# Two-layer modulated SwiGLU, Hyena and attention network over prompt and sample tokens

A Trainium2 kernel in Tile, and a series of changes to it. Each change is traced through the code, then its result is given.

The kernel runs six parts over 768 tokens, 512 of a prompt and 256 of a sample: each of two layers has a SwiGLU part, a mixer of Hyena convolution and masked attention, and a second SwiGLU part. Activations lie feature-major in SBUF; `pe` multiplies operands split into high and low F32R halves into eight PSUM banks, and `act` and `vec` evacuate the results, which they and `gp` normalise and split again. Most of the modulation coefficients are built in `mods[l]` by `ada_steps` generators queued in `background` and advanced between pieces of matrix work. Working tiles share tags with fixed slot counts, such as ten of `slot_s`, seven of `slot_r` and six of `slot_t`, and the residual stream is parked in DRAM in `x_spill`. Semaphores generated from the recorded tile accesses order the engines and the DMA queues.

## The inputs

The reference program's inputs, by name, type and shape:

~~~text
x_prompt: float32 [1, 512, 1024]
x_sample: float32 [1, 256, 1024]
c_prompt: float32 [1, 1024]
c_sample: float32 [1, 1024]
ada_w: float32 [2, 1024, 9216]
ada_b: float32 [2, 9216]
ffn1_wi: float32 [2, 1024, 5632]
ffn1_wo: float32 [2, 2816, 1024]
ffn2_wi: float32 [2, 1024, 5632]
ffn2_wo: float32 [2, 2816, 1024]
ln_g: float32 [2, 3, 1024]
ln_b: float32 [2, 3, 1024]
w_in: float32 [2, 1024, 2304]
w_out: float32 [2, 1024, 1024]
sink: float32 [2, 8]
grp_norm_g: float32 [2, 1024]
hy_conv_w: float32 [2, 3, 1536]
hy_conv_b: float32 [2, 1536]
hy_w1: float32 [2, 33, 64]
hy_b1: float32 [2, 64]
hy_w2: float32 [2, 64, 64]
hy_b2: float32 [2, 64]
hy_w3: float32 [2, 64, 64]
hy_b3: float32 [2, 64]
hy_w4: float32 [2, 64, 1024]
hy_freq: float32 [2, 64]
hy_decay: float32 [2, 2, 512]
hy_bias: float32 [2, 512]
~~~

## The kernel

This version passes the check below. Parts that the changes do not touch are left out, as marked.

~~~python
import math
from contextlib import ExitStack
import numpy as np
import concourse.bass as bass
import concourse.tile as tile
from concourse import mybir
from concourse.masks import make_identity
from concourse._compat import with_exitstack
F32 = mybir.dt.float32
F32R = mybir.dt.float32r
AF = mybir.ActivationFunctionType
ALU = mybir.AluOpType
AX = mybir.AxisListType
P = 128
D = 1024
ND = D // P
LP, LS = 512, 256
T = LP + LS
NF = 22
DEPTH = 2
NH = 8
HD = 64
ALPHA = float((2 * DEPTH) ** 0.25)
LN_EPS = 1e-5
RMS_EPS = 1e-6
SEQ = (slice(0, LP), slice(LP, T), slice(0, LP // 2), slice(LP // 2, LP))
SLEN = (LP, LS, LP // 2, LP // 2)
SOFF = (0, LP, 0, LP // 2)
NTOK = (LP // P, LS // P, LP // P // 2, LP // P // 2)
OF = (0, 1, 0, 0)
CHUNKS = ((0, 1, 2, 3), (4, 5, 6, 7), (8, 9, 10, 11), (12, 13, 14, 15), (16, 17, 18), (19, 20, 21))
UNTIL = tuple(c[-1] + 2 for c in CHUNKS[:-2]) + (NF, NF)
MAGIC = 12582912.0
TWO_PI_HI = 6.28125
TWO_PI_LO = 2.0 * math.pi - TWO_PI_HI
NEG = -1.0e30
class _View:
    def __init__(self, key):
        self.key = key
    def __getitem__(self, _):
        return self
    def __getattr__(self, _):
        return lambda *a, **k: self
class _Engine:
    def __init__(self, mem, real):
        self._mem, self._real = mem, real
# ... lines 47 to 56 left out
class _Memory:
    def __init__(self, nc, tc, ctx, sizes, last):
        self.real, self.sizes, self.clock, self.n, self.last = nc is not None, sizes, 0, 0, last
        if self.real:
            self.pool = ctx.enter_context(tc.tile_pool(name="main", bufs=1, reuse_waits="tile"))
            self.psum = ctx.enter_context(tc.tile_pool(name="psum", bufs=1, space=bass.MemoryType.PSUM,
                                                   reuse_waits="tile"))
            self.dram_pool = ctx.enter_context(tc.tile_pool(name="dram", bufs=1, space=bass.MemoryType.DRAM))
            self.slots = {tag: [[0, i, ""] for i in range(count)] for tag, count in sizes.items()}
    def engine(self, real):
        return _Engine(self, real)
    def alloc(self, tag, shape, dtype):
# ... lines 69 to 81 left out
        return pool.tile([P] + shape, dtype, name=f"{name}_{key}", tag=name)[:]
    def const(self, name, shape, dtype=F32):
        if not self.real:
            return _View(None)
        return self.pool.tile([P] + shape, dtype, tag=name, name=name)[:]
    def dram(self, name, shape):
        return self.dram_pool.tile(shape, F32, name=name) if self.real else _View(None)
SLOTS = {"slot_s": 10, "slot_w": 6, "slot_r": 7, "slot_t": 6, "bank": 8, "tiny": 12}
NHEAD = 3
HT = T // 2
# ... lines 92 to 120 left out
def _program(mem, nc, x_in, c_col, c_row, w_units, ada_nat, ada_t, ada_b, ln_p, conv_p, sink_in, grp_in,
# ... lines 122 to 124 left out
    def slot_s(shape, dtype=F32):
        return mem.alloc("slot_s", shape, dtype)
    def slot_w(shape, dtype=F32R):
        return mem.alloc("slot_w", shape, dtype)
    def slot_r(shape, dtype=F32):
        return mem.alloc("slot_r", shape, dtype)
    slot_q = slot_r
    def slot_t(shape, dtype=F32):
        return mem.alloc("slot_t", shape, dtype)
    def bank(dtype=F32):
        return mem.alloc("bank", [512], dtype)
    def tiny(shape):
        return mem.alloc("tiny", shape, F32)
    const = mem.const
    def f32(ap):
        return ap.bitcast(F32)
    def tt(out, a, b, op, eng=vec):
        eng.tensor_tensor(out=out, in0=a, in1=b, op=op)
    def ts(out, a, s1, s2=None, op0=ALU.mult, op1=ALU.add, eng=vec):
        if s2 is None:
            eng.tensor_scalar(out=out, in0=a, scalar1=s1, scalar2=None, op0=op0)
        else:
            eng.tensor_scalar(out=out, in0=a, scalar1=s1, scalar2=s2, op0=op0, op1=op1)
    def stt(out, a, s, b, op0, op1):
        vec.scalar_tensor_tensor(out=out, in0=a, scalar=s, in1=b, op0=op0, op1=op1)
    def acopy(out, a):
        act.activation(out=out, in_=a, func=AF.Copy)
    def affine(out, a, scale, bias):
        act.activation(out=out, in_=a, func=AF.Identity, scale=scale, bias=bias)
    def mm(out, lhsT, rhs, start, stop, **more):
        pe.matmul(out, lhsT, rhs, start=start, stop=stop, **more)
# ... lines 156 to 197 left out
    def blk(w, part, b):
        return w[:, part, b * P:(b + 1) * P]
# ... lines 200 to 208 left out
    def drain():
        while background:
            pump(1)
    class Feat:
        def __init__(self, dtype=F32):
            self.dtype, self.t = dtype, {}
        def more(self, i):
            self.t[i] = slot_s([4, T], self.dtype)
            return self.t[i]
        def __call__(self, d, cols):
            if d // 4 not in self.t:
                self.more(d // 4)
            return self.t[d // 4][:, d % 4, cols]
    def new_h():
        return Feat(F32R), Feat(F32R)
# ... lines 224 to 228 left out
    def reduce_tok(out, b, nt):
        vec.tensor_reduce(out=out, in_=b[:, :nt * P].rearrange("p (t c) -> p t c", c=P), axis=AX.X, op=ALU.add)
    def spread(col_ap, nt):
# ... lines 232 to 234 left out
        return b
    def split_to(hi, lo, src):
        acopy(hi, src)
        tt(lo, src, f32(hi), ALU.subtract)
    class Norm:
        def __init__(self, x, l, which, coef, nxt):
# ... lines 241 to 243 left out
            self.Q = slot_t([T])
            self.r, self.mr, self.sq, self.waiting = {}, {}, None, []
        def plain(self, d, s, ps):
            x = self.x(d, SEQ[s])
            stt(x, ps, self.coef[:, d, OF[s]:OF[s] + 1], x, ALU.mult, ALU.add)
        def add(self, d, s, ps):
# ... lines 250 to 255 left out
            else:
# ... lines 257 to 259 left out
                self.sq = (d, s, sq)
        def squares(self):
            if self.sq is not None:
                d, s, sq = self.sq
                q = self.Q[:, SEQ[s]]
                tt(q, q, sq, ALU.add, eng=vec if s or d % 2 else gp)
                self.sq = None
# ... lines 267 to 283 left out
        def bcast(self, s):
            nt = NTOK[s]
            self.r[s] = spread(self.r[s], nt)
            self.mr[s] = spread(self.mr[s], nt)
        def result(self, s, d):
# ... lines 289 to 293 left out
            sp.dma_start(y_out[:, d, c], x)
        def apply(self, s, d):
            n, c = SLEN[s], SEQ[s]
            x, t = self.x(d, c), slot_t([n])
            tt(t, x, self.r[s][:, :n], ALU.mult)
            if len(self.waiting) > 1:
                self.low()
            tt(t, t, self.mr[s][:, :n], ALU.subtract)
            ts(x, t, lnp[:, self.l, self.which, 0, d:d + 1], lnp[:, self.l, self.which, 1, d:d + 1], eng=gp)
            hh, hl, G, B = self.nxt
            v = t if self.full is None else self.full(d, c)
            affine(hh(d, c), t, G[:, d, s:s + 1], B[:, d, s:s + 1])
            affine(v, t, G[:, d, s:s + 1], B[:, d, s:s + 1])
            self.waiting.append((hl(d, c), hh(d, c), v))
# ... lines 308 to 311 left out
    def coef_of(l, mod, c0):
        c = tiny([ND, 2])
        ts(c, mods[l][:, mod], c0, c0)
        return c
    def modul(l, mod, ln):
        G = tiny([ND, 2])
        B = tiny([ND, 2])
# ... lines 319 to 336 left out
        def __init__(self, hh, hl, done):
            self.hh, self.hl, self.done = hh, hl, done
        def k(self, outs, w, k):
            mm3(outs, w, k, lambda s: self.hh(k, SEQ[s]), lambda s: self.hl(k, SEQ[s]), k == 0, k == ND - 1)
        def unit(self, i):
            w = w_take()
            bp, bs = bank(), bank()
            for out in ((bp[:, :LP], 0), (bs[:, :LS], 1)):
                for k in range(ND):
                    self.k([out], w, k)
            w_ahead(2)
            self.done(i, 0, bp[:, :LP])
            self.done(i, 1, bs[:, :LS])
        def early(self):
            pass
# ... lines 352 to 381 left out
        def __init__(self, rs):
            self.rs, self.n, self.ws = rs, len(rs), []
            self.hooks, self.begun, self.room, self.ahead = {}, {}, 6, 2
# ... lines 385 to 427 left out
    def final(os, norm, proj, n_head, after=None):
        sample_out(os, norm)
        o = os[-1]
        n_units = sum(o.n for o in os)
        when = (0, 2, 3) if n_units > 4 else (1, 3, 4)
        for d in range(ND):
            bp, more = o.place(0, d)
            for i, part in enumerate(os):
                part.d([(bp, 0)], d, more=more or i > 0, less=part is not o)
            w_ahead(min(4, 6 - n_units + sum((d + 1) * part.n // 8 for part in os)))
            if d == when[0]:
                norm.stats(1)
            if d == when[1]:
                norm.bcast(1)
            for i in range(2 * (d - when[2]), 2 * (d - when[2]) + 2):
                if 0 <= i < ND:
                    norm.apply(1, i)
            norm.add(d, 0, bp)
        for i in range(2 * (ND - when[2]), ND):
            norm.apply(1, i)
        norm.low()
        norm.low()
        norm.squares()
        w_ahead(6)
        def hook(i):
            if i == 0:
                norm.stats(0)
            elif i == 2:
                norm.bcast(0)
                for d in range(ND):
                    norm.apply(0, d)
                norm.low()
                norm.low()
                after()
            if i == 0:
                proj.early()
        proj.head(n_head, hook)
# ... lines 465 to 486 left out
    def swiglu(x, hh, hl, l, which):
# ... lines 488 to 506 left out
        proj.fast, proj.early, proj.mid, proj.late = fast, fast.early, fast.mid, fast.late
        def rest(end):
            coef = None
            os = []
# ... lines 511 to 536 left out
    class Fast:
        def __init__(self, hh, hl, place, a_of, which):
# ... lines 539 to 541 left out
            self.left = (lambda: None,) * 3
        def full(self, d, cols):
            if not self.f:
                self.f["low"] = slot_s([4, T])
# ... lines 546 to 548 left out
        def joined(self, d):
            al = slice(0, T)
            tt(self.full(d, al), f32(self.hh(d, al)), f32(self.hl(d, al)), ALU.add)
        def early(self):
            self.load(NHEAD, slot_r)
        def mid(self):
            for d in range(4):
                self.mixed(d)
# ... lines 557 to 627 left out
        def prep_d(self, j):
            return self.one(j, "v4", self.vs.pop(j)[:, 3], slot_r([2, 512], F32R))
# ... lines 630 to 667 left out
            def gate():
                tt(sg[:, 1], st["b2"], sg[:, 1], ALU.add)
                act.activation(out=sg[:, 1], in_=sg[:, 1], func=AF.Silu)
            def up():
                stt(sg[:, 1], st["u"], -1.0, sg[:, 1], ALU.mult, ALU.mult)
            def split():
                a = self.a_of(j)
                split_to(a[:, 0], a[:, 1], sg.rearrange("p a b -> p (a b)"))
            return gate, up, split
        def period(self, before_chunk):
# ... lines 678 to 729 left out
            self.j = n
    def load_cb(cb):
        for s in range(2):
            sp.dma_start(cb[s], c_row[s:s + 1, :].to_broadcast([P, D]))
    def ada_steps(l, tiles, base, cb, fresh=True):
        raws = {}
        def load(i):
            if i < len(tiles):
                raws[i] = slot_q([D])
                sp.dma_start(raws[i], ada_t[base + i])
        load(0)
        load(1)
        for t in cb if fresh else ():
            act.activation(out=t, in_=t, func=AF.Silu)
        flat = mods[l][:].rearrange("p m d s -> p (m d) s")
        for i, n in enumerate(tiles):
            raw = raws.pop(i)
            junk = slot_t([D], mybir.dt.bfloat16)
            for s in range(2):
                vec.tensor_tensor_reduce(out=junk, in0=raw, in1=cb[s], scale=1.0, scalar=0.0, op0=ALU.mult,
                                         op1=ALU.add, accum_out=flat[:, n, s:s + 1])
            load(i + 2)
            if n % ND == ND - 1:
                m = n // ND
                ab = tiny([ND])
                sp.dma_start(ab, ada_b[:, l, m * ND:(m + 1) * ND])
                tt(mods[l][:, m], mods[l][:, m], ab[:].unsqueeze(2).to_broadcast([P, ND, 2]), ALU.add)
            yield
# ... lines 758 to 803 left out
    def load_dft(table, n=2):
        t = slot_w([2, 2, n, 256])
        gp.dma_start(t, table)
        return t
    g_main = mem.dram("g_main", [DEPTH, 2, P, 3072])
    g_samp = mem.dram("g_samp", [DEPTH, 2, P, 1024])
    class Filters:
# ... lines 811 to 823 left out
        def window(self, t):
            act.activation(out=wins[:, t % 2], in_=self.dec, func=AF.Exp, scale=tneg[:, t:t + 1])
# ... lines 826 to 846 left out
        def flush(self):
            if self.late is not None:
# ... lines 849 to 851 left out
                for dr in range(2):
                    tt(self.at(dr, 1, t), vs[dr], f32(self.at(dr, 0, t)), ALU.subtract, eng=gp if dr else vec)
                self.late = None
        def trans(self, b, dr, ri, ft, tok):
            for kt in range(2):
                m_h, m_l = (dfw[:, i, ri, kt, ft * P:(ft + 1) * P] for i in range(2))
                h, lo = self.at(dr, 0, tok + kt), self.at(dr, 1, tok + kt)
                mm(b, m_h, h, kt == 0, False)
                mm(b, m_h, lo, False, False)
                mm(b, m_l, h, False, kt == 1)
        def put(self, fn, ft, g, ri):
            for hf in range(2):
                fn(self.gst[hf][:, ft, g, ri, :], slice(hf * 256, (hf + 1) * 256))
        def spectra(self, ft, side=lambda: None):
            if ft == 0:
# ... lines 867 to 869 left out
            for dr in range(2):
                pair = None if self.spare else slot_q([2, 512])
                for ri in range(2):
                    b = bank()
                    self.trans(b, dr, ri, ft, 0)
                    v = slot_t([512]) if self.spare else pair[:, ri]
                    acopy(v, b)
                    base.append(v)
                    side()
            c0, s0, e0, h0 = base
            self.put(lambda o, c: tt(o, c0[:, c], e0[:, c], ALU.add, eng=gp), ft, 0, 0)
            self.put(lambda o, c: tt(o, h0[:, c], s0[:, c], ALU.subtract, eng=gp), ft, 0, 1)
            for dr, ri, v, sg, op, g in ((0, 0, s0, 0, ALU.add, 1), (0, 1, c0, 0, ALU.subtract, 1),
                                         (1, 0, h0, 0, ALU.add, 2), (1, 1, e0, 1, ALU.add, 2)):
                b = bank()
                self.trans(b, dr, ri, ft, 2)
                self.put(lambda o, c: stt(o, v[:, c], sgn[:, sg:sg + 1], b[:, c], ALU.mult, op), ft, g, ri)
                side()
            for ri in range(2):
                b = bank()
                self.trans(b, ri, ri, ft, 4)
                acopy(self.gss[:, :, ft, ri, :], b.rearrange("p (a c) -> p a c", c=256))
            if ft == 1:
                for hf in range(2):
# ... lines 894 to 918 left out
    for i in range(2):
        sp.dma_start(x.more(i), x_in[:, 4 * i:4 * i + 4, :])
    bt = bank()
    ams = []
    def mods_part(i):
        if i < 4:
            ams.append(slot_t([512]))
            acopy(ams[i][:2], pa[i][:2, :512])
        i -= 1
        am = ams[i] if i >= 0 else None
# ... lines 929 to 931 left out
    def sides(*fs):
        it = iter(fs)
        return lambda: next(it)()
    def skip():
        pass
# ... lines 937 to 943 left out
    G, B = modul(0, 0, None)
# ... lines 945 to 949 left out
    def first_h(d):
        for c, s in ((SEQ[0], 0), (SEQ[1], 1)):
            affine(h[0](d, c), x(d, c), G[:, d, s:s + 1], B[:, d, s:s + 1])
            v = slot_t([SLEN[s]])
            if s:
                affine(v, x(d, c), G[:, d, s:s + 1], B[:, d, s:s + 1])
            else:
                ts(v, x(d, c), G[:, d, s:s + 1], B[:, d, s:s + 1])
            tt(h[1](d, c), v, f32(h[0](d, c)), ALU.subtract, eng=vec if s else gp)
    hs = [lambda d=d: first_h(d) for d in range(ND)]
    filt[1].spectra(0, sides(hs[0], hs[1], hs[2], skip, hs[3], skip, hs[4], skip))
    w_load(3)
    filt[1].spectra(1, sides(hs[5], hs[6], hs[7], skip, skip, skip, skip, lambda: w_ahead(2)))
    cb = [slot_q([D]) for _ in range(2)]
    load_cb(cb)
    x_spill = mem.dram("x_spill", [P, ND, T])
    gp.dma_start(x_spill, x_in)
    def mixer(l, x_prev, hh, hl):
        ct, pm, uts, x0 = {}, {}, {}, []
        def conv(i, s, ps, dst):
            cp = convp[:, l, i]
            n = SLEN[s]
            affine(dst, ps, cp[:, 1:2], cp[:, 3:4])
            stt(dst[:, 1:], ps[:, :n - 1], cp[:, 0:1], dst[:, 1:], ALU.mult, ALU.add)
            stt(dst[:, :n - 1], ps[:, 1:], cp[:, 2:3], dst[:, :n - 1], ALU.mult, ALU.add)
        def piece(i, s):
            if i < 4:
                if s == 0:
                    return slot_t([LP])
                if i % 3 == 0:
                    ct["pack"] = slot_t([3, LS])
                return ct["pack"][:, i % 3]
# ... lines 982 to 984 left out
        def done(i, s, ps):
            if i < 4 and s == 1:
                if i == 0:
                    ct["z"] = slot_q([4, LS])
                acopy(ct["z"][:, i], ps)
                return
            if i < 4 and s == 0 and ct["z"] is not None:
                z, ct["z"] = ct["z"], None
                for j in range(4):
                    hyena_in(j, 1, z[:, j])
            hyena_in(i, s, ps)
        def hyena_in(i, s, ps):
            if i < 8:
                c = i // 2
                v = piece(i, s)
                conv((8 if i % 2 == 0 else 4) + c, s, ps, v)
                if i % 2 == 0:
                    ct[(c, s)] = v
                else:
                    u = ct.pop((c, s))
                    tt(u, u, v, ALU.mult)
                    if c not in pm:
                        pm[c] = slot_t([3, 2, P])
                    u = u.rearrange("p (b t) -> p b t", t=256)
                    bk = slice(0, 2) if s == 0 else slice(2, 3)
                    for j, op in enumerate((ALU.add, ALU.subtract)):
                        tt(pm[c][:, bk, j, :], u[:, :, :P], u[:, :, :P - 1:-1], op, eng=gp)
            else:
                if not x0:
                    x0.append(slot_s([4, T]))
                conv(i - 8, s, ps, x0[0][:, i - 8, SEQ[s]])
        proj = Proj(hh, hl, done)
        def u_transposes(hf):
            ut = slot_s([2, 6, 256], F32R)
            uts[hf] = ut
            for tp in range(3):
                b = bank()
                for t in range(2):
                    for c in range(2):
                        pe.transpose(b[:, (2 * t + c) * P:(2 * t + c + 1) * P], pm[2 * hf + c][:, tp, t, :], idf)
                hi = ut[:, 0, 2 * tp:2 * tp + 2, :].rearrange("p a b -> p (a b)")
                lo = ut[:, 1, 2 * tp:2 * tp + 2, :].rearrange("p a b -> p (a b)")
                acopy(hi, b)
                tt(lo, b, f32(hi), ALU.subtract)
        def u_spectrum(hf, dfw):
            ut = uts.pop(hf)
            U = slot_s([2, 3, 2, 256])
            for bk in range(3):
                for ft in range(2):
                    b = bank()
                    for ri in range(2):
                        o = b[:, ri * 256:(ri + 1) * 256]
                        m_h, m_l = (dfw[:, i, ri, 0, ft * P:(ft + 1) * P] for i in range(2))
                        h, lo = ut[:, 0, 2 * bk + ri, :], ut[:, 1, 2 * bk + ri, :]
                        mm(o, m_h, h, True, False)
                        mm(o, m_h, lo, False, False)
                        mm(o, m_l, h, False, True)
                    acopy(U[:, ft, bk].rearrange("p a b -> p (a b)"), b)
            return U
        class Hyena:
            def __init__(self, hf, U):
                self.hf, self.U, self.ys, self.b = hf, U, {}, {}
                self.gm = slot_s([2, 3, 2, 256])
                sp.dma_start(self.gm.rearrange("p a b c d -> p (a b c d)"), g_main[l, hf])
                self.gs = slot_q([2, 2, 256])
                sp.dma_start(self.gs.rearrange("p a b c -> p (a b c)"), g_samp[l, hf])
            def products(self, a):
                Y = slot_q([2, 2, 256])
                srcs = [(self.gs, 2)] if a == 2 else [(self.gm[:, :, (a - b) % 3], b) for b in range(2)]
                terms = [[], []]
                for g, bk in srcs:
                    for gi in range(2):
                        for ri in range(2):
                            ui = gi if ri == 0 else 1 - gi
                            terms[ri].append((g[:, :, gi, :], self.U[:, :, bk, ui, :], gi == 1 and ri == 1))
                def term(ri, i, p=None, eng=vec):
                    gv, uv, _ = terms[ri][i]
                    p = slot_t([2, 256]) if p is None else p
                    tt(p, gv, uv, ALU.mult, eng=eng)
                    return p
                def plus(y, ri, i, p, eng=vec):
                    tt(y, y, p, ALU.subtract if terms[ri][i][2] else ALU.add, eng=eng)
                ys = slot_w([2, 2, 2, 256])
                n = len(terms[0])
                if n > 2:
                    rest = term(1, 2, eng=gp)
                    plus(rest, 1, 3, term(1, 3, eng=gp), eng=gp)
                term(0, 0, Y[:, 0])
                for i in range(1, n):
                    plus(Y[:, 0], 0, i, term(0, i))
                acopy(ys[:, 0, 0], Y[:, 0])
                term(1, 0, Y[:, 1])
                plus(Y[:, 1], 1, 1, term(1, 1))
                tt(ys[:, 1, 0], Y[:, 0], f32(ys[:, 0, 0]), ALU.subtract, eng=gp)
                if n > 2:
                    tt(Y[:, 1], Y[:, 1], rest, ALU.add)
                split_to(ys[:, 0, 1], ys[:, 1, 1], Y[:, 1])
                self.ys[a] = ys
            def inverse(self, a, dinv):
                ys = self.ys.pop(a)
                b = bank()
                for c in range(2):
                    o = b[:, c * 256:(c + 1) * 256]
                    for n in range(4):
                        ri, ft = n // 2, n % 2
                        lh, ll = (ys[:, i, ri, ft, c * P:(c + 1) * P] for i in range(2))
                        rh, rl = (dinv[:, i, ri, ft, :] for i in range(2))
                        mm(o, lh, rh, n == 0, False)
                        mm(o, lh, rl, False, False)
                        mm(o, ll, rh, False, n == 3)
                self.b[a] = b
            def gate(self, a):
                xv = x0[0][:, 2 * self.hf:2 * self.hf + 2, a * 256:(a + 1) * 256]
                tt(xv, self.b.pop(a).rearrange("p (a b) -> p a b", b=256), xv, ALU.mult)
        class Rms:
            def __init__(self, o, gcol, s):
                self.o, self.gcol, self.s = o, gcol, s
            def squares(self):
                c_, n = SEQ[self.s], SLEN[self.s]
                self.Q = slot_t([n])
                for c in range(4):
                    sq = self.Q if c == 0 else slot_t([n])
                    act.activation(out=sq, in_=self.o[:, c, c_], func=AF.Square)
                    if c:
                        tt(self.Q, self.Q, sq, ALU.add)
            def stats(self):
                nt = NTOK[self.s]
# ... lines 1112 to 1117 left out
            def bcast(self):
                self.R = spread(self.st[:, 4:8], NTOK[self.s])
            def apply(self, on, cs=range(4), eng=vec):
                c_, n = SEQ[self.s], SLEN[self.s]
                late = []
                def low():
                    hi, lo, v = late.pop(0)
                    tt(lo, v, f32(hi), ALU.subtract, eng=eng)
                for c in cs:
                    v = slot_t([n])
                    stt(v, self.o[:, c, c_], grp[:, l, self.gcol + c:self.gcol + c + 1], self.R[:, :n],
                        ALU.mult, ALU.mult)
                    hi, lo = on[c // 2][:, 0, c % 2, c_], on[c // 2][:, 1, c % 2, c_]
                    acopy(hi, v)
                    late.append((hi, lo, v))
                    if len(late) > 1:
                        low()
                low()
        def run(end):
# ... lines 1137 to 1161 left out
            hy1.products(1)
            proj.unit(11)
            hy1.gate(0)
            hy1.inverse(1, dinv)
            hy1.products(2)
            hy1.gate(1)
            rms = [Rms(x0[0], 4, s) for s in range(2)]
            on_hy = []
            att = []
            def side(i):
                if i == 0:
                    rms[0].squares()
                elif i == 1:
                    hy1.inverse(2, dinv)
                    hy1.gate(2)
                elif i == 2:
                    rms[1].squares()
                elif i == 3:
                    for r in rms:
                        r.stats()
                elif i == 4:
                    for r in rms:
                        r.bcast()
                    on_hy.append(slot_s([2, 2, T], F32R))
                    act.activation(out=tiny([24])[:, :4], in_=mhalf, func=AF.Exp)
                elif i == 5:
                    rms[0].apply(on_hy, (0,), eng=gp)
                    rms[1].apply(on_hy, (0, 1), eng=gp)
                elif i == 6:
                    att.append(Attention(qT, kT, vh, vl))
                    att[0].scores(0)
                    rms[0].apply(on_hy, (1,), eng=gp)
                elif i == 7:
                    att[0].norms(0)
                    att[0].scores(1)
                elif i == 8:
                    att[0].turned_lo(0)
                    att[0].exps(1)
            def transposed(qs, tp, dst):
                for t in range(2):
                    bt = bank(F32R)
                    for j in range(4):
                        pe.transpose(bt[:, j * P:(j + 1) * P], qs[:, t, j * P:(j + 1) * P], ident)
                    cols = slice((2 * tp + t) * P, (2 * tp + t + 1) * P)
                    acopy(dst[:, :, cols], f32(bt).rearrange("p (a b) -> p a b", b=P))
            later = None
            qT = []
            for g in range(3):
# ... lines 1210 to 1217 left out
                for tp in range(3):
                    b = bank()
                    for t in range(2):
                        cols = slice((2 * tp + t) * P, (2 * tp + t + 1) * P)
                        o = b[:, t * 256:(t + 1) * 256]
                        for k in range(ND):
                            w = (wa, wb)[k // 4]
                            r_h, r_l = (w[:, i, (k % 4) * 256:(k % 4 + 1) * 256] for i in range(2))
                            h, lo = hh(k, cols), hl(k, cols)
                            mm(o, h, r_h, k == 0, False)
                            mm(o, h, r_l, False, False)
                            mm(o, lo, r_h, False, k == ND - 1)
                    if later is not None:
                        transposed(*later)
                    nh = 4 if g else 2
                    bv = b.rearrange("p (t h e) -> p t h e", t=2, e=HD)
                    qf = slot_t([2, 4, HD])
                    acopy(qf.rearrange("p t h e -> p (t h e)"), b)
                    if g == 2 and tp == 1:
                        att[0].exps(0)
# ... lines 1238 to 1251 left out
                    if g:
                        qs = slot_q([2, 4, 2, HD], F32R)
                        acopy(qs[:, :, :, 0, :], qf)
                        tt(qs[:, :, :, 1, :], qf, f32(qs[:, :, :, 0, :]), ALU.subtract)
                        flat = qs.rearrange("p t a b e -> p t (a b e)")
                    else:
                        qs = slot_q([2, 2, 2, 2, HD], F32R)
                        for t in range(2):
                            kf = qf[:, t, 0:2]
                            for e in range(2):
                                acopy(qs[:, t, :, 0, e, :], kf)
                            for e in range(2):
                                tt(qs[:, t, :, 1, e, :], kf, f32(qs[:, t, :, 0, e, :]), ALU.subtract)
                        vf = qf[:, :, 2:4].rearrange("p t h e -> p t (h e)")
                        split_to(vh[:, 2 * tp:2 * tp + 2], vl[:, 2 * tp:2 * tp + 2], vf)
                        flat = qs.rearrange("p t a b c e -> p t (a b c e)")
                    later = (flat, tp, dst)
                    if tp < 2:
                        w_ahead(tp + 1)
                    side(3 * g + tp)
            return attention(att[0], rms, on_hy, lambda: transposed(*later), end)
        class Attention:
            def __init__(self, qT, kT, vh, vl):
# ... lines 1275 to 1281 left out
            def scores(self, u):
                qb, g = self.units[u]
                k0, k1 = self.keys(u)
                n = (k1 - k0) * P
                m0 = (k0 - (qb - 1)) * P
                pv = self.p[u] = slot_w([4, 384], F32)
                sm = self.tinies[u] = tiny([24])
                mx, m, nm, es = (sm[:, 4 * i:4 * i + 4] for i in range(4))
                mk = mask.rearrange("p a b -> p (a b)")
                outs = []
                for h in range(4):
                    two = n <= 256 and h % 2
                    b = b if two else bank()
                    o = b[:, 256:256 + n] if two else b[:, :n]
                    outs.append(o)
                    q = self.qT[g][:, h, qb * P:(qb + 1) * P]
                    mm(o, q, self.kT[:, g, 0, k0 * P:k1 * P], True, False)
                    mm(o, q, self.kT[:, g, 1, k0 * P:k1 * P], False, True)
                for h, o in enumerate(outs):
                    vec.tensor_tensor_reduce(out=pv[:, h, :n], in0=o, in1=mk[:, m0:m0 + n], scale=1.0,
                                             scalar=NEG, op0=ALU.add, op1=ALU.max, accum_out=mx[:, h:h + 1])
                sk = sink[:, l, 4 * g:4 * g + 4]
                stt(m, mx, 0.125, sk, ALU.mult, ALU.max)
                ts(nm, m, -1.0, None)
                tt(es, sk, m, ALU.subtract)
# ... lines 1307 to 1315 left out
            def norms(self, u):
                k0, k1 = self.keys(u)
                n = (k1 - k0) * P
                pv, sm = self.p[u], self.tinies.pop(u)
                es, den, rd = (sm[:, 4 * i:4 * i + 4] for i in range(3, 6))
                tt(den, den, es, ALU.add)
                vec.reciprocal(rd, den)
                for h in range(4):
                    if h < 2:
                        ts(pv[:, h, :n], pv[:, h, :n], rd[:, h:h + 1], None)
                    else:
                        act.activation(out=pv[:, h, :n], in_=pv[:, h, :n], func=AF.Copy, scale=rd[:, h:h + 1])
            def turned(self, u):
# ... lines 1329 to 1331 left out
                for j in range(k1 - k0):
# ... lines 1333 to 1335 left out
                    p2 = slot_q([2, 512], F32R)
                    acopy(p2[:, 0], b)
                    bs.append((p2, b))
                self.parts[u] = bs
            def turned_lo(self, u):
                for p2, b in self.parts[u]:
                    tt(p2[:, 1], b, f32(p2[:, 0]), ALU.subtract)
            def values(self, u, oT):
# ... lines 1344 to 1346 left out
                ps = self.parts.pop(u)
                for j, (p2, _) in enumerate(ps):
                    k = k0 + j
                    mm(ob, self.vh[:, k], p2[:, 0], j == 0, False)
                    mm(ob, self.vh[:, k], p2[:, 1], False, False)
                    mm(ob, self.vl[:, k], p2[:, 0], False, j == len(ps) - 1)
                r = slice(64 * g, 64 * g + 64)
                acopy(oT[r, :, qb * P:(qb + 1) * P], ob[r, :].rearrange("p (a b) -> p a b", b=P))
        def attention(at, rms, on_hy, last_q, end):
            xn = Feat()
            def reload():
                i = len(xn.t)
                gp.dma_start(xn.more(i), x_spill[:, 4 * i:4 * i + 4, :])
            reload()
            on_hy.append(slot_s([2, 2, T], F32R))
            coef = coef_of(l, 5, 1.0 / ALPHA)
            Q = []
            def on_parts(on, k):
                return on[k // 2][:, 0, k % 2], on[k // 2][:, 1, k % 2]
            def block_squares(qb):
                if not Q:
                    Q.append(slot_t([T]))
                cols = slice(qb * P, (qb + 1) * P)
                sq = slot_t([4, P])
                act.activation(out=sq, in_=oT[:, :, cols], func=AF.Square)
                tt(sq[:, 0:2], sq[:, 0:2], sq[:, 2:4], ALU.add, eng=gp)
                tt(Q[0][:, cols], sq[:, 0], sq[:, 1], ALU.add, eng=gp)
            oT = slot_s([4, T])
            o_hy = Out([on_parts(on_hy, k) for k in range(4)])
            fill = [(d, ks) for d in range(6) for ks in ((0, 1), (2, 3))]
            share = (0, 0, 1, 1, 1, 1, 1, 1, 1, 1, 1, 2)
            fbank = {}
            def filler():
                d, ks = fill.pop(0)
                if ks[0] == 0:
                    fbank[d] = (bank(), bank())
                bp, bs = fbank[d]
                o_hy.d([(bp[:, :LP], 0), (bs[:, :LS], 1)], d, ks)
                def add():
                    for s, b in ((0, bp[:, :LP]), (1, bs[:, :LS])):
                        stt(xn(d, SEQ[s]), b, coef[:, d, s:s + 1], xn(d, SEQ[s]), ALU.mult, ALU.add)
                return add if ks[0] else lambda: None
            on_at, done = [], []
            rms_at = [Rms(oT, 0, s) for s in range(2)]
            for u in range(1, 13):
                if 1 < u < 12:
                    at.scores(u)
                if u > 1:
                    at.turned(u - 1)
                    if u < 12:
                        at.exps(u)
                else:
                    filler()
                    last_q()
                if u > 1:
                    at.turned_lo(u - 1)
                if done:
                    block_squares(done.pop())
                if u == 1:
                    rms[0].apply(on_hy, (2, 3), eng=gp)
                elif u == 2:
                    rms[1].apply(on_hy, (2, 3), eng=gp)
                    reload()
                elif u == 6:
                    rms_at[1].Q = Q[0][:, SEQ[1]]
                    rms_at[1].stats()
                elif u == 7:
                    rms_at[1].bcast()
                    on_at.append(slot_s([2, 2, T], F32R))
                elif u == 8:
                    rms_at[1].apply(on_at, (0, 1), eng=gp)
                elif u == 11:
                    on_at.append(slot_s([2, 2, T], F32R))
                    rms_at[1].apply(on_at, (2, 3), eng=gp)
                adds = [filler() for _ in range(share[u - 1])]
                if u < 12:
                    at.norms(u)
                for add in adds:
                    add()
                at.values(u - 1, oT)
                if at.units[u - 1][1]:
                    done.append(at.units[u - 1][0])
            block_squares(done.pop())
            while fill:
                filler()()
            w_ahead(2)
            o_at = Out([on_parts(on_at, k) for k in range(4)])
            o_at.room = 8
            def hook1():
                rms_at[0].Q = Q[0][:, SEQ[0]]
                rms_at[0].stats()
            def hook2():
                for d in (6, 7):
# ... lines 1440 to 1442 left out
                    if d == 6:
                        rms_at[0].bcast()
                        rms_at[0].apply(on_at, (0, 1))
                for d in (6, 7):
                    b = bank()
                    o_hy.d([(b[:, :LS], 1)], d, less=True)
                    o_at.begun[(1, d)] = b[:, :LS]
                rms_at[0].apply(on_at, (2, 3))
            o_hy.ws.append(w_take())
            o_at.hooks.update({2: hook1, 3: hook2})
            w_state["eng"] = vec
            return end([o_at], xn, coef)
        return proj, run
    PARTS = [(l, k) for l in range(DEPTH) for k in range(3)]
    def make_part(i, x, h):
        l, k = PARTS[i]
        return mixer(l, x, *h) if k == 1 else swiglu(x, *h, l, k)
    def finish(i, os, x, coef):
        l, which = PARTS[i]
        if i + 1 == len(PARTS):
            results(os, Norm(x, l, which, coef, None))
            return None
        nl, nk = PARTS[i + 1]
        h = new_h()
        norm = Norm(x, l, which, coef, h + modul(nl, 3 * nk, (l, which)))
        nxt = make_part(i + 1, x, h)
        if nk != 1:
            norm.full = nxt[0].fast.full
        def spill():
            for j in range(2):
                gp.dma_start(x_spill[:, 4 * j:4 * j + 4, :], x.t[j])
        final(os, norm, nxt[0], 4 if nk == 1 else 2 * NHEAD, spill)
        return nxt
    background.append(ada_steps(0, list(range(16, 72)), 0, cb))
    part = make_part(0, x, h)
    for i in range(2 * NHEAD):
        part[0].unit(i)
        pump(1)
        if i == 0:
            part[0].fast.load(NHEAD)
        elif i < 5:
            part[0].fast.joined(i - 1)
            part[0].fast.joined(i + 3)
            part[0].fast.mixed(i - 1)
        if i == 4:
            part[0].late()
    for i in range(len(PARTS)):
        if i in (2, 3):
            cb = [slot_q([D]) for _ in range(2)]
            load_cb(cb)
            half = range(40) if i == 2 else range(40, 72)
            background.append(ada_steps(1, list(half), 56 + half[0], cb))
        part = part[1](lambda os, xx, coef, i=i: finish(i, os, xx, coef))
def _blocks(w, order):
    out = [w[k * P:(k + 1) * P, c * P:(c + 1) * P] for k, c in order]
    return [np.concatenate(out[i:i + 8], axis=1) for i in range(0, len(out), 8)]
def _col_unit(w, c):
    return _blocks(w, [(k, c) for k in range(ND)])
def _ffn_units(wi, wo):
    units = []
    def gu(j):
        units.extend(_col_unit(wi, j))
        units.extend(_col_unit(wi, NF + j))
    nj = 0
    for ci, chunk in enumerate(CHUNKS):
        while nj < UNTIL[ci]:
            gu(nj)
# ... lines 1510 to 1512 left out
def _attn_perm():
    return np.concatenate([np.concatenate([np.arange(HD) + HD * i, np.arange(HD) + HD * (i + 4)]) for i in range(4)])
def _mix_units(w_in, w_out):
# ... lines 1516 to 1522 left out
    for g in (2, 0, 1):
        for half in range(2):
            units.append(np.concatenate([w_in[k * P:(k + 1) * P, g * 256:(g + 1) * 256]
                                         for k in range(4 * half, 4 * half + 4)], axis=1))
    wa, wh = w_out[:512][_attn_perm()], w_out[512:]
    order = [(k, d) for d in range(ND) for k in range(4)]
# ... lines 1529 to 1533 left out
    def r12(v):
        m, e = np.frexp(v)
        return np.ldexp(np.round(m * 4096.0), e - 12)
# ... lines 1537 to 1565 left out
def _feat(v):
    v = v.reshape(v.shape[:-1] + (v.shape[-1] // P, P))
    return np.ascontiguousarray(np.moveaxis(v, -1, 0))
def _layout(i):
    dft, z, tneg, rope, mask, sgn = _constants()
    x = np.concatenate([i["x_prompt"][0], i["x_sample"][0]], axis=0)
    a = {}
    a["x_in"] = np.ascontiguousarray(x.T.reshape(ND, P, T).transpose(1, 0, 2))
    c = np.concatenate([i["c_prompt"], i["c_sample"]], axis=0)
    a["c_col"] = np.ascontiguousarray(c.T.reshape(ND, P, 2).transpose(1, 0, 2))
# ... lines 1576 to 1596 left out
    w23 = np.zeros((P, 2, P), np.float32)
    for j, n in enumerate(("hy_w2", "hy_w3")):
        for l in range(DEPTH):
            w23[64 * l:64 * l + 64, j, 64 * l:64 * l + 64] = i[n][l]
# ... lines 1601 to 1606 left out
_ARGS = ["x_in", "c_col", "c_row", "w_units", "ada_nat", "ada_t", "ada_b", "ln_p", "conv_p", "sink_in", "grp_in",
         "f_z", "f_w1", "f_v", "f_w23", "f_w4", "f_decay", "f_bias", "f_t", "dft_k", "dft_y", "dft_u", "rope_in", "mask_in", "sgn_in"]
def kernel(**inputs):
# ... lines 1610 to 1615 left out
    args = [nc.dram_tensor(n, arrays[n].shape, _mybir.dt.from_np(arrays[n].dtype), kind="ExternalInput").ap()
            for n in _ARGS]
    out = nc.dram_tensor("y_out", (P, ND, T), F32, kind="ExternalOutput").ap()
# ... lines 1619 to 1624 left out
~~~

## The check

Each version is built for the chip and then run in the instruction-level simulator with its race detector on. The run must end, and the outputs must be finite and agree with the reference within bounds. A version can fail by a data race (a PSUM bank conflict among them), a semaphore race, a deadlock, NaN or inf, wrong values, a read of memory that it has not written, or a refusal by the build. The simulator fills memory that was never written with NaN and refuses most reads of bytes that still belong to an earlier tile. Tile gives a tile its slot at its first write; tiles of one tag take their slots in the order in which the code first writes them, while other ready work may be reordered; a deadlock over slots is found when the kernel is built.

## Change 1, to the kernel above

~~~diff
--- before.py
+++ after.py
@@ -1473,7 +1473,7 @@
                 gp.dma_start(x_spill[:, 4 * j:4 * j + 4, :], x.t[j])
         final(os, norm, nxt[0], 4 if nk == 1 else 2 * NHEAD, spill)
         return nxt
-    background.append(ada_steps(0, list(range(16, 72)), 0, cb))
+    background.append(ada_steps(0, list(range(16, 64)), 0, cb))
     part = make_part(0, x, h)
     for i in range(2 * NHEAD):
         part[0].unit(i)
~~~

The change shortens the background `ada_steps` run for layer 0 from tiles 16–71 to tiles 16–63, so that run ends eight tiles earlier. Two things are to be checked: whether every block of `mods[0]` that `coef_of` and `modul` read is written before its read, and whether the slot order of `slot_r` and `slot_t` still lets every later tile get its slot without those eight steps.

`mods[l]` has 72 tiles, nine blocks of `ND` = 8, three blocks to a part. `modul(nl, 3 * nk, (l, which))` starts at block 3k, and the mixer, k = 1, takes `coef_of(l, 5, 1.0 / ALPHA)`, block 3k + 2. For `PARTS[2]`, which is (0, 2), the same pattern makes the `coef` handed to `Norm` block 8, tiles 64 to 71. The step for tile `n` writes it with `accum_out=flat[:, n, s:s + 1]` from row `base + i` of `ada_t`.

The range 16 to 71 covered rows 0 to 55, and layer 1 starts at row 56. The shortened range stops at tile 63, row 47. The writes of tiles 64 to 71 and the bias addition for `m` = 8 are gone, so `ts(c, mods[l][:, mod], c0, c0)` reads sixteen columns per partition of `mods[0]` that were never written.

Each dropped step took one `raw` in `slot_r` and one `junk` in `slot_t`, and nothing outside `ada_steps` uses either. Dropping them only removes holders, so the kernel gets as far as that unwritten read.

Verdict: it reads memory that it has not written, or goes out of bounds.

Result: the version read memory that it had not written, or went out of bounds.

~~~text
RuntimeError: Attempt to read data for sbuf tensor mods0_79 (id: 15) accessed memory that's uninitialized
~~~

## Change 2, to the kernel above

~~~diff
--- before.py
+++ after.py
@@ -1174,6 +1174,7 @@
                 elif i == 1:
                     hy1.inverse(2, dinv)
                     hy1.gate(2)
+                    rms[0].squares()
                 elif i == 2:
                     rms[1].squares()
                 elif i == 3:
@@ -1185,12 +1186,12 @@
                     on_hy.append(slot_s([2, 2, T], F32R))
                     act.activation(out=tiny([24])[:, :4], in_=mhalf, func=AF.Exp)
                 elif i == 5:
-                    rms[0].apply(on_hy, (0,), eng=gp)
-                    rms[1].apply(on_hy, (0, 1), eng=gp)
+                    rms[0].apply(on_hy, (0,))
+                    rms[1].apply(on_hy, (0, 1))
                 elif i == 6:
                     att.append(Attention(qT, kT, vh, vl))
                     att[0].scores(0)
-                    rms[0].apply(on_hy, (1,), eng=gp)
+                    rms[0].apply(on_hy, (1,))
                 elif i == 7:
                     att[0].norms(0)
                     att[0].scores(1)
~~~

The change adds a call of `rms[0].squares()` at `side(1)` beside the one at `side(0)`, and moves the subtractions of three `apply` calls from `gp` to `vec`. Two things are to be checked: whether `rms[0].Q` holds one complete sum of squares when `stats()` reads it, and whether the `slot_t` tiles of `squares` and `apply` all get slots without a circular wait.

`squares()` binds a new `slot_t` tile to `self.Q` at every call: `act` squares channel 0 into it, and `vec` adds channels 1 to 3. It reads `self.o[:, c, c_]`, columns 0 to 511. `hy1.gate(0)` and `hy1.gate(1)`, which write those columns, stand before `rms` is made; `hy1.gate(2)`, between the two calls, writes columns 512 to 767. Both calls see the same data. `stats()` at `side(3)` uses the tile bound at `side(1)`, where each channel enters once, and the first tile ends with its third addition.

Each `sq` ends at its own addition, so the extra call needs two live tiles, the new `Q` and one `sq`. `side(2)` already keeps both `Q` tiles and one `sq`, three of six slots. In `apply`, `if len(late) > 1` limits `v` to two tiles. A subtraction on `vec` waits for `act`'s copy into `hi`, which waits for the `stt` of the same `v`, earlier on `vec`. Each wait, for data or for a slot, points to an earlier line, so no circle closes.

Verdict: it passes the check.

Result: the version passed the check.

## Change 3, to the kernel above

~~~diff
--- before.py
+++ after.py
@@ -1369,8 +1369,8 @@
                 cols = slice(qb * P, (qb + 1) * P)
                 sq = slot_t([4, P])
                 act.activation(out=sq, in_=oT[:, :, cols], func=AF.Square)
-                tt(sq[:, 0:2], sq[:, 0:2], sq[:, 2:4], ALU.add, eng=gp)
-                tt(Q[0][:, cols], sq[:, 0], sq[:, 1], ALU.add, eng=gp)
+                tt(sq[:, 0:2], sq[:, 0:2], sq[:, 2:4], ALU.add)
+                tt(Q[0][:, cols], sq[:, 0], sq[:, 1], ALU.add)
             oT = slot_s([4, T])
             o_hy = Out([on_parts(on_hy, k) for k in range(4)])
             fill = [(d, ks) for d in range(6) for ks in ((0, 1), (2, 3))]
@@ -1403,9 +1403,9 @@
                 if done:
                     block_squares(done.pop())
                 if u == 1:
-                    rms[0].apply(on_hy, (2, 3), eng=gp)
+                    rms[0].apply(on_hy, (2, 3))
                 elif u == 2:
-                    rms[1].apply(on_hy, (2, 3), eng=gp)
+                    rms[1].apply(on_hy, (2, 3))
                     reload()
                 elif u == 6:
                     rms_at[1].Q = Q[0][:, SEQ[1]]
@@ -1414,10 +1414,10 @@
                     rms_at[1].bcast()
                     on_at.append(slot_s([2, 2, T], F32R))
                 elif u == 8:
-                    rms_at[1].apply(on_at, (0, 1), eng=gp)
+                    rms_at[1].apply(on_at, (0, 1))
                 elif u == 11:
                     on_at.append(slot_s([2, 2, T], F32R))
-                    rms_at[1].apply(on_at, (2, 3), eng=gp)
+                    rms_at[1].apply(on_at, (2, 3))
                 adds = [filler() for _ in range(share[u - 1])]
                 if u < 12:
                     at.norms(u)
~~~

The change moves the additions of `block_squares` and the low-part subtractions of four `apply` calls in `attention` from `gp` to `vec`. Two things are to be checked: whether `vec`, running them in its own order, can release every `slot_t` tile without a circular wait with `act` and `pe`, and whether `Q[0][:, SEQ[1]]` is fully written before `rms_at[1].stats()` reads it.

`block_squares` takes one `slot_t` tile `sq`, which `act` fills and the second addition ends; `Q[0]` stays held through the loop. It finishes before `apply` is called, and `if len(late) > 1` limits `apply` to two `v` tiles, so these take at most three of six slots, and the change adds no tile. On `vec` a subtraction waits for `act`'s copy into `hi`, fed by an earlier `stt` on `vec`. The additions wait for `Square`, which reads `oT` columns copied by `at.values` in earlier iterations, behind matmuls whose `p2` tiles `turned_lo` had finished. Each wait points back in the code. The Trainium skill's PSUM page calls the ScalarE and VectorE queues strict FIFO, and `tc.manual_schedule()` in `encoder_kernel` makes each engine issue its instructions in the written order, so here no instruction is queued ahead of one that it waits for.

`SEQ[1]` is columns 512 to 767, two blocks of 128. The `block_squares` calls stand above the `u == 6` branch with the same columns, and in the passing kernel they cover what `stats()` reads. Only the writing engine differs. The recorded accesses still order each `tt(Q[0][:, cols], ...)` on those columns before that read, and the first addition on `sq` before the second.

Verdict: it passes the check.

Result: the version passed the check.
